# A change to a kernel

A Trainium2 kernel in raw Bass. Each change is traced through the code before it is run; then its result is given, and at the end why.

## The inputs

From the reference program:

~~~python
D_MODEL = 1024
BATCH = 1
SEQ = 256
DEPTH = 1
MEM_LEN = 256
D_MIX = D_MODEL
SSD_DIM = D_MIX // 2
SSD_HEAD_DIM = 64
SSD_HEADS = SSD_DIM // SSD_HEAD_DIM
SSD_GROUPS = 2
SSD_STATE = 64
CONV_K = 4
CHUNK = 128
SB_DIM = D_MIX - SSD_DIM
SB_HEAD_DIM = 64
SB_HEADS = SB_DIM // SB_HEAD_DIM
Q_BLOCK = 128
XA_HEADS = 4
XA_HEAD_DIM = 128
XA_DIM = XA_HEADS * XA_HEAD_DIM
D_FF = 4 * D_MODEL
EPS = 1e-5
GN = SSD_GROUPS * SSD_STATE
CONV_DIM = SSD_DIM + 2 * GN
IN_DIM = SSD_DIM + CONV_DIM + SSD_HEADS + 3 * SB_DIM
DEPTH_2 = 2
N_MIXERS = 2
N_CONV_LAYERS = (DEPTH_2 + N_MIXERS - 1) // N_MIXERS
N_NSA_LAYERS = DEPTH_2 // N_MIXERS
CONV_WIDTH = 31
N_HEADS = 16
HEAD_DIM = 64
N_KV = 4
GROUP = N_HEADS // N_KV
ROT_DIM = HEAD_DIM // 4
ROPE_THETA = 500000.0
CMP_LEN = 32
CMP_STRIDE = 16
CMP_HIDDEN = 256
SEL_LEN = 64
SEL_TOPK = 16
WINDOW = 512
D_FF_2 = 2816
FFN_CONV_WIDTH = 3
EPS_2 = 1e-6
PROJ_SIZES = (N_HEADS * HEAD_DIM,) + (N_KV * HEAD_DIM,) * 6 + (3 * N_HEADS,)
def setup_inputs(seed=0):
    out = dict(first_inputs(seed))
    for name, value in second_inputs(seed + 1).items():
        if name != "x":
            out[name + "_2"] = value
    return out
def setup_inputs(seed=0):
    import zlib
    import numpy as np
    out = dict(_drawn_inputs(seed))
    spreads = {}
    factors = {'conv_b': 3.416,
     'ssd_norm_g': 4.237,
     'sb_norm_g': 4.076,
     'norm_xa_g': 8.0,
     'norm_mem_g': 8.0,
     'norm_ff_g': 3.09,
     'conv_b_pw1_2': 3.88,
     'conv_ln_b_2': 4.075,
     'nsa_q_norm_2': 8.0,
     'nsa_kc_norm_2': 8.0,
     'nsa_ks_norm_2': 8.0,
     'nsa_kw_norm_2': 8.0,
     'nsa_pe_k_2': 8.0,
     'ffn_b_dw_2': 4.377}
    for name, (base, spread) in spreads.items():
        noise = np.random.default_rng([zlib.crc32(name.encode()), seed]).standard_normal(out[name].shape)
        drawn = base * np.exp(spread * noise) if base else spread * noise
        out[name] = __import__('jax').numpy.asarray(drawn.astype(out[name].dtype))
    for name, factor in factors.items():
        out[name] = (out[name] * factor).astype(out[name].dtype)
    return out
~~~

## The kernel

This version passes the check below. Parts that the changes do not touch are left out, as marked.

~~~python
from contextlib import ExitStack
import numpy as np
import concourse.bass as bass
from concourse import mybir
P = 128
T = 256
TT = T // P
D = 1024
KD = D // P
CH = 1024
RAW = 6
SPL = 4
# ... lines 13 to 48 left out
CONSTS = [("ident", 128), ("neg_ones", 128), ("neg_upto", 128), ("tri", 128), ("strict", 128),
          ("block_ones", 128), ("rope", 128), ("neg_causal", 128), ("cmp_neg", 32), ("cmp_01", 32),
          ("v_mask", 128), ("ident2", 64), ("cos", T), ("sin", T)]
# ... lines 52 to 64 left out
NORMS = ["mix", "mem", "ssd", "sb", "xa", "ff", "final", "mix2_0", "ln", "ffn2_0", "mix2_1", "ffn2_1"]
NORM = {n: i for i, n in enumerate(NORMS)}
NORM_DIM = {"ssd": 512, "sb": 512}
SQ_COUNT = {"ssd": 4, "sb": 4}
SQ_BASE = {}
_n = 0
for _name in NORMS:
    SQ_BASE[_name] = _n
# ... lines 73 to 80 left out
def program(nc, x_d, mem_d, stream_d, vec_d, const_d, small_d, out_d):
    stack = ExitStack()
    with stack:
        def sb(name, shape, dt=F32, where=stack):
            return where.enter_context(nc.sbuf_tensor(name, shape, dt))
        sems = {}
        def sem(name):
            if name not in sems:
                sems[name] = stack.enter_context(nc.semaphore(name))
            return sems[name]
# ... lines 91 to 93 left out
        SQ = sb("SQ", [P, KD, T])
# ... lines 95 to 101 left out
        LNV = sb("LNV", [P, T])
        RS = sb("RS", [P, T])
        RS2 = sb("RS2", [P, T])
        SSUM = sb("SSUM", [P, T])
        ONES = sb("ONES", [P, P])
        EPS = sb("EPS", [P, 2])
# ... lines 108 to 124 left out
        CE = SQ[:, 4:6, :].rearrange("p k (h l) -> p (k h) l", h=2)
        MM = (A["MM0"], ABC[:, 1])
        SEG = (CV[:, 0:4, :].rearrange("p k (h l) -> p (k h) l", h=2),
               XP.rearrange("p k t -> p (k t)")[:, 0:1024].rearrange("p (h l) -> p h l", h=8))
        EA = ABC[:, 0]
        XC = MEM[:, 4:8, :].rearrange("p k t -> p (k t)").rearrange("p (a n) -> p a n", a=2)
        XCD = CV[:, 4:6, :].rearrange("p k t -> p (k t)")
        CBM, ACL, DS, DSX = (A[n] for n in ("CBM", "ACL", "DS", "DSX"))
        ST = SQ[:, 7]
        SBE = MEM[:, 0:4, :].rearrange("p k t -> p (k t)").rearrange("p (a n) -> p a n", a=2)
        SBP = MEM[:, 4:8, :].rearrange("p k t -> p (k t)").rearrange("p (a n) -> p a n", a=2)
# ... lines 136 to 142 stand in the diff
                   ("TA", [P, 2, T], F32), ("AP_", [P, 2, T + 2], F32), ("CA", [P, 2, T], F32),
                   ("SA", [P, 2, T], F32), ("VA", [P, 2, T], F32)])
        GU, UH, UL, TA, APD, CA, SA, VA = (C[n] for n in ("GU", "UH", "UL", "TA", "AP_", "CA", "SA", "VA"))
        E = group([("HS", [P, 6, 2, T], F32),
                   ("QN", [P, 8, T], F32), ("QP", [P, 8, T], F32), ("KN", [P, 2, T], F32), ("KZ", [P, 2, 4, T], F32),
                   ("KCV", [P, 4, T], F32), ("CBUF", [P, 2, 4, T], F32),
                   ("NV", [P, TT, 512 + 64], F32), ("GT", [P, TT, 48], F32),
                   ("ZF", [P, 2, 16, 60], F32),
# ... lines 151 to 156 left out
        big = stack.enter_context(nc.psum_tensor("big", [P, 4, 512], F32))
        mis = stack.enter_context(nc.psum_tensor("mis", [P, 2, 512], F32))
# ... lines 159 to 163 left out
        sq_ready, nps_ready, rstd_ready = sem("sq_ready"), sem("nps_ready"), sem("rstd_ready")
        dve_chain, act_chain, pool_chain = sem("dve_chain"), sem("act_chain"), sem("pool_chain")
        def vec(name, i=0):
            return VEC[:, VCOL[name] + i:VCOL[name] + i + 1]
        def con(name, a=0, b=None):
            w = dict(CONSTS)[name]
            return CON[:, CCOL[name] + a:CCOL[name] + (w if b is None else b)]
# ... lines 171 to 185 left out
        class Chain:
            def __init__(self, eng, sem_):
                self.eng, self.sem, self.base, self.k, self.turn, self.per = eng, sem_, 0, 0, None, 0
            def add(self, ins):
                self.k += 1
                ins.then_inc(self.sem, 1)
                return self.value()
# ... lines 193 to 195 left out
            def link(self, ins):
                self.eng.wait_ge(self.sem, self.add(ins))
# ... lines 198 to 206 left out
        class Splitter:
# ... lines 208 to 213 left out
            def in_loop(self, turn, per_turn, cs):
                self.one(turn, per_turn, cs)
# ... lines 216 to 219 left out
        XSTAT = DSX[:, :].rearrange("p (s a t) -> p s a t", s=3, a=2)
# ... lines 221 to 238 left out
        def XO(h):
            return (big[:, 3, 0:T], mis[:, 1, 0:T])[h % 2]
# ... lines 241 to 262 left out
        def pe_nsa(pe, tile, token_major, three, rstd_columns, chunk_ready, acc_ready):
            def head_sums(n):
# ... lines 265 to 268 left out
                pe.matmul(mis[:, 0, 0:w], con("block_ones"), SH[:, n % 2, 0:w], start=True, stop=True,
                          skip_group_check=True).then_inc(sem("hn_ps"), 1)
            def rotate(n):
# ... lines 272 to 275 left out
                pe.matmul(mis[:, 1, 0:T], con("rope"), x, start=True, stop=True,
# ... lines 277 to 303 left out
            def turn_hidden():
                pe.wait_ge(sem("h1t_done"), 2)
                for i in range(4):
                    ins = pe.transpose(big[:, 0, P * i:P * i + 60], H1T[0:60, i // 2, P * (i % 2):P * (i % 2) + P],
                                       con("ident")[0:60, 0:60])
# ... lines 309 to 417 left out
        def act_nsa(act, ch, sp, rstd):
            link = ch.link
            def square(n, ready):
                act.wait_ge(acc_free, ready)
                act.activation(SH[:, n % 2], QR[:, n % 2], ACT.Square).then_inc(sem("hsq_done"), 1)
            def head_rstd(n):
# ... lines 424 to 428 left out
                act.activation(RH[:, n % 2, 0:w], LH[:, n % 2, 0:w], ACT.Exp, scale=-0.5).then_inc(sem("hrs_done"), 1)
# ... lines 430 to 441 left out
            def z_high(kv):
                act.wait_ge(sem("zf_done"), kv + 1)
                act.activation(ZH[:, kv], ZF[:, kv], ACT.Copy).then_inc(sem("zh_done"), 1)
            for n in range(NORMED + 1):
# ... lines 446 to 452 left out
                if n == 4:
                    z_high(1)
                    act.wait_ge(sem("gate_done2"), 1)
                    act.activation(GT[:, :, :], GT[:, :, :], ACT.Exp, scale=-1.0).then_inc(sem("gate_exp"), 1)
                if n == 5:
                    sp.to(START["nsa_q2"] + AHEAD)
                    for kv in range(2):
                        act.wait_ge(acc_free, TILE["ck_w1"] + kv + 1)
                        act.activation(HE[0:60, kv], H1T[0:60, kv], ACT.Exp, scale=-1.0).then_inc(sem("h1_exp"), 1)
            act.wait_ge(sem("kc_copied"), 1)
            act.activation(SH[:, NORMED % 2, 0:60], KC[:, :], ACT.Square).then_inc(sem("hsq_done"), 1)
# ... lines 464 to 466 left out
            act.activation(SC[:, :, 0:N_CMP], SC[:, :, 0:N_CMP], ACT.Exp).then_inc(sem("sc_exp"), 1)
            sp.to(START["nsa_out"] + AHEAD)
            for i in range(N_HEADS2 + 3):
                if 1 <= i <= N_HEADS2:
# ... lines 471 to 473 left out
                    act.activation(PT[:, (i - 1) % 2, 0, :], mis[:, 0, 0:384], ACT.Copy).then_inc(sem("at_pt_act"), 1)
                if i < N_HEADS2:
# ... lines 476 to 478 left out
                    for br in range(2):
                        for tt, (a, b) in enumerate(((0, P), (P, P + T))):
                            ins = act.activation(PP[:, i % 2, br, a:b], big[:, 2 * (i % 2) + br, a:b], ACT.Exp,
                                                 bias=RM3[:, i % 2, br, tt:tt + 1],
# ... lines 483 to 486 left out
                if i == 1:
                    act.wait_ge(sem("pct_ps"), 1)
                    act.activation(PCT.rearrange("p s t -> p (s t)"), acc[:, 1, :], ACT.Copy).then_inc(sem("pct_done"), 1)
                if i >= 4 and i % 2 == 0:
                    j = (i - 4) // 2
                    act.wait_ge(sem("at_pair"), j + 1)
                    act.activation(YH[:, j], acc[:, 1, 0:T], ACT.Copy).then_inc(yh_ready, 1)
        def dve_nsa(dve, ch, sp, used, scaled, rstd_done):
# ... lines 495 to 497 left out
            dve.tensor_copy(NCR[:, :], con("neg_causal")).then_inc(sem("consts_rounded"), 1)
# ... lines 499 to 508 left out
            def rotated(n):
# ... lines 510 to 515 left out
                dve.tensor_tensor(T2[:, n % 2], mis[:, 1, 0:T], con("sin"), ALU.mult).then_inc(sem("hrot_read"), 1)
                if n < 4:
                    dve.wait_ge(sem("hrot_read"), n + 1)
                    dve.wait_ge(sem("kz_zero"), 1)
                    for e in range(2):
                        h = slice(64 * e, 64 * e + 64)
                        dve.tensor_tensor(KZ[h, e, n], T1[h, n % 2], T2[h, n % 2], ALU.add).then_inc(sem("kz_done"), 1)
            def positions(kv):
# ... lines 524 to 530 left out
                dve.wait_ge(dve_chain, last)
                dve.sem_inc(sem("zf_done"), 1)
            def z_low(kv):
                dve.wait_ge(sem("zh_done"), kv + 1)
                dve.tensor_tensor(ZL[:, kv], ZF[:, kv], ZH[:, kv].bitcast(F32), ALU.subtract).then_inc(sem("zl_done"), 1)
            def gate_inputs():
# ... lines 537 to 542 left out
                dve.wait_ge(dve_chain, last)
# ... lines 544 to 554 left out
            def hidden_turned():
# ... lines 556 to 564 left out
                dve.wait_ge(dve_chain, last)
                dve.sem_inc(sem("hrep_done"), 1)
            def compressed():
# ... lines 568 to 570 left out
                dve.tensor_tensor(VB[:, :, :], big[:, 1, 0:T].rearrange("p (s d) -> p s d", s=2),
                                  con("v_mask").unsqueeze(1).broadcast_to([P, 2, P]), ALU.mult).then_inc(sem("vb_done"), 1)
# ... lines 573 to 644 left out
            for i in range(N_HEADS2 + 3):
# ... lines 646 to 656 left out
                if 1 <= i <= N_HEADS2:
# ... lines 658 to 664 left out
                    dve.tensor_copy(PT[:, hh % 2, 1, :], mis[:, 1, 0:384]).then_inc(sem("at_pt_dve"), 1)
                    dve.wait_ge(dve_chain, inverse)
# ... lines 667 to 669 left out
                if 2 <= i <= N_HEADS2 + 1:
# ... lines 671 to 673 left out
                    if i > N_HEADS2:
                        dve.wait_ge(dve_chain, scales)
# ... lines 676 to 679 left out
                if i >= 4 and i % 2 == 0:
                    j = (i - 4) // 2
                    dve.wait_ge(yh_ready, Y_BASE["nsa"] + j + 1)
                    dve.tensor_tensor(YL[:, j], acc[:, 1, 0:T], YH[:, j].bitcast(F32), ALU.subtract).then_inc(yl_ready, 1)
                if 2 <= i <= N_HEADS2 + 1:
# ... lines 685 to 688 left out
                    dve.tensor_tensor(OT[:, j % 2, :, 64 * e:64 * e + 64], ob[:, 0], ob[:, 1],
                                      ALU.add).then_inc(sem("at_ot"), 1)
        def pool_nsa(pool):
            pool.memset(KZ[:, :, :, :], 0.0).then_inc(sem("kz_zero"), 1)
            for n in range(4, NORMED):
                pool.wait_ge(sem("hrot_read"), n + 1)
                pool.tensor_tensor(QP[:, n - 4], T1[:, n % 2], T2[:, n % 2], ALU.add).then_inc(sem("hp_done"), 1)
# ... lines 696 to 725 left out
        def _(pe):
# ... lines 727 to 735 left out
            def sum_square(name, k):
                n = SQ_COUNT.get(name, 8)
                pe.wait_ge(sq_ready, SQ_BASE[name] + k + 1)
                ins = pe.matmul(mis[:, 0, 0:T], ONES[:, :], SQ[:, k], start=k == 0, stop=k == n - 1,
                                skip_group_check=True)
                if k == n - 1:
                    ins.then_inc(nps_ready, 1)
            def sum_squares(name):
                for k in range(SQ_COUNT.get(name, 8)):
                    sum_square(name, k)
            def summed_squares(name):
                pe.wait_ge(sem("ssum_ready"), SUMMED.index(name) + 1)
                pe.matmul(mis[:, 0, 0:T], ONES[:, :], SSUM[:, :], start=True, stop=True,
                          skip_group_check=True).then_inc(nps_ready, 1)
            def rstd_columns(out, name):
                pe.wait_ge(rstd_ready, NORM[name] + 1)
# ... lines 752 to 794 left out
            for j in range(6):
                c = START["xbc"] + j
                tile(c, j, XH, XL, base=xl0 if j == 0 else None, first=j < 2, norm="mix" if j == 0 else None)
                if j == 3:
                    pe.wait_ge(sem("const_loaded"), 16)
                    rstd_columns(mis[:, 1, 16:18], "mix")
                    sum_squares("mem")
# ... lines 802 to 806 left out
            for tt in range(TT):
                for k in range(KD):
                    ins = pe.matmul(mis[:, 1, tt * 8:tt * 8 + 8], G[:, k, tt * P:tt * P + P],
# ... lines 810 to 815 left out
            for c in range(TT):
                for j in range(4):
                    ins = pe.transpose(big[:, c, j * P:j * P + P], XB[:, j, c * P:c * P + P], con("ident"))
# ... lines 819 to 825 left out
            pe.transpose(big[:, 3, 256:384], XB[:, 4, 0:P], con("ident")).then_inc(sem("bt_ps"), 1)
# ... lines 827 to 829 left out
            for c in range(TT):
                pe.matmul(mis[:, 1, 32 + 8 * c:40 + 8 * c], con("tri"), AN[:, c, :], start=True, stop=True,
                          skip_group_check=True)
            pe.matmul(mis[:, 1, 48:56], ONES[:, :], AN[:, 0, :], start=True, stop=True,
# ... lines 834 to 836 left out
            for c in range(TT):
                for h in range(8):
                    ins = pe.matmul(big[:, 2 * c + h // 4, (h % 4) * P:(h % 4 + 1) * P], ABC[:, c, h, :], con("tri"),
# ... lines 840 to 843 left out
            for g in range(2):
                ins = pe.matmul(mis[64 * g:64 * g + 64, 0, 0:256], BT[:, 64 * g:64 * g + 64],
# ... lines 846 to 873 left out
            def later(h):
                pe.wait_ge(sem("sb_sp"), h + 1)
                z, s = big[:, h % 2, :], SBP[:, h % 2, :]
                pe.matmul(z[:, 0:T], con("neg_upto"), s[:, 0:T], start=False, stop=True, skip_group_check=True)
                pe.matmul(z[:, P:T], con("neg_ones"), s[:, T:T + P], start=False, stop=True, skip_group_check=True)
                pe.matmul(z[:, T:T + P], con("neg_upto"), s[:, T:T + P], start=False, stop=True,
# ... lines 880 to 889 left out
            for i in range(SB_HEADS + 2):
# ... lines 891 to 900 left out
                if i == 3:
                    sum_squares("ssd")
            sum_squares("sb")
# ... lines 904 to 913 left out
            def xa_turn(h):
# ... lines 915 to 917 left out
                for m in range(2):
                    for tt in range(TT):
                        ins = pe.transpose(big[:, 2, m * T + tt * P:m * T + tt * P + P],
                                           SEG_P(h)[:, tt, m * P:m * P + P], con("ident"))
# ... lines 922 to 979 left out
            sum_squares("final")
# ... lines 981 to 983 left out
                         norm="mix2_0" if i == 0 else None)
            def taps(p):
                pe.wait_ge(sem("up_ready"), 2 * p + 2)
                pe.wait_ge(sem("diagonals"), p + 1)
                if p >= 2:
                    pe.wait_ge(sem("cx_whole"), 2 * p - 2)
                halves = [(r, c, slice(64 * r, 64 * r + 64), slice(64 * c, 64 * c + 64)) for r in range(2) for c in range(2)]
                for i in range(PE_TAPS):
# ... lines 992 to 1005 stand in the diff
            gated(1)
            for p in range(4):
                if p < 3:
# ... lines 1009 to 1020 stand in the diff
                C0, T0 = START[f"ffn{i}"], TILE[f"ffn{i}"]
                base_u = FF_TILES + i * UP_TILES
                tile(C0, T0, XH, XL, base=(xl_ready, 8 * PREP[f"ffn2_{i}"]))
                summed_squares(f"ffn2_{i}")
                tile(C0 + 1, T0 + 1, XH, XL)
                def step(c, tl, uc, cs, ts, us, first):
                    tile(c, tl, XH, XL, slot=cs % SPL, bank=ts % 2)
                    tile(c + 1, tl + 1, XH, XL, slot=(cs + 1) % SPL, bank=(ts + 1) % 2)
                    pe.wait_ge(u_low, uc)
                    wide(c + 2, (cs + 2) % SPL, us % 2, first, False)
                for t, js in turns_of_up(pe):
                    cs, ts, us = C0 + 3 * js - 1, T0 + 2 * js, base_u + js
                    step(plus(t, 12, cs), plus(t, 8, ts), plus(t, 4, us), cs, ts, js - 1, js == 1)
# ... lines 1034 to 1042 left out
        def _(act):
            ch = Chain(act, act_chain)
            link = ch.link
            def high(turn, per, cs):
                act.wait_ge(raw_loaded[cs % RAW], plus(turn, 16 * per // RAW, 16 * (cs // RAW + 1)))
                if cs >= SPL:
                    act.wait_ge(w_used, plus(turn, per, cs - SPL + 1))
                act.activation(WH[:, cs % SPL], WR[:, cs % RAW], ACT.Copy).then_inc(w_high, 1)
            sp = Splitter(high)
            def prep_one(name, k):
                act.wait_ge(gx_ready, 8 * PREP[name] + k + 1)
                act.activation(XH[:, k], G[:, k], ACT.Copy).then_inc(xh_ready, 1)
                act.activation(SQ[:, k], X[:, k], ACT.Square).then_inc(sq_ready, 1)
# ... lines 1056 to 1058 left out
            def rstd(name, out):
                act.wait_ge(nps_ready, NORM[name] + 1)
                e = EPS[:, int(NORM[name] > NORM["final"]):int(NORM[name] > NORM["final"]) + 1]
                link(act.activation(LNV[:, :], mis[:, 0, 0:T], ACT.Ln, bias=e, scale=1.0 / NORM_DIM.get(name, D)))
                act.activation(out[:, :], LNV[:, :], ACT.Exp, scale=-0.5).then_inc(rstd_ready, 1)
            def y_high(stage, k):
                act.wait_ge(gy_ready, GY_BASE[stage] + k + 1)
                act.activation(YH[:, k], GY[:, k], ACT.Copy).then_inc(yh_ready, 1)
            act.preload_act_table_set("natural_log_exp_and_others")
# ... lines 1068 to 1071 left out
            rstd("mix", RS)
            link(act.activation(EAL[:, :], VEC[:, VCOL["a_log"]:VCOL["a_log"] + 8], ACT.Exp))
            sp.to(4)
            act.wait_ge(sem("mem_loaded"), 16)
            for k in range(KD):
                act.activation(SQ[:, k], MEM[:, k], ACT.Square).then_inc(sq_ready, 1)
            sp.to(4 + AHEAD)
            rstd("mem", RS2)
# ... lines 1080 to 1089 left out
            act.preload_act_table_set("natural_log_exp_and_others")
            act.wait_ge(sem("dtr_done"), 1)
            link(act.activation(DTE[:, :, :], DTE[:, :, :], ACT.Exp))
            act.activation(DTE[:, :, :], DTE[:, :, :], ACT.Ln, bias=1.0).then_inc(sem("dte_done"), 1)
            sp.to(START["mem_k"] + 2 + AHEAD)
            act.wait_ge(sem("ds_in"), 1)
            act.activation(DS[:, :], DS[:, :], ACT.Exp).then_inc(sem("ds_done"), 1)
            act.wait_ge(sem("seg_ps"), 2)
            act.activation(EA[:, :, :], big[:, 2:4, :].rearrange("p a (h l) -> p (a h) l", h=4),
                           ACT.Exp).then_inc(sem("ea_done"), 1)
            for c in range(TT):
                act.wait_ge(sem("seg_done"), 8 * c + 8)
                act.activation(SEG[c], SEG[c], ACT.Exp).then_inc(sem("seg_exp"), 1)
                sp.to(START["mem_k"] + 3 + c + AHEAD)
            def sb_soft(h):
# ... lines 1105 to 1107 left out
                link(act.activation(e, e, ACT.Exp, scale=-1.0))
                act.activation(e, e, ACT.Ln, bias=1.0).then_inc(sem("sb_ln"), 1)
            def sb_exp(h):
                act.wait_ge(sem("sb_arg"), h + 1)
                w = SBW[:, h % 2, 0:384]
                act.activation(w, w, ACT.Exp).then_inc(sem("sb_we"), 1)
            for i in range(SB_HEADS + 1):
# ... lines 1115 to 1119 left out
                if i == 1:
                    for p in range(4):
                        act.wait_ge(sem("ys_done"), p + 1)
                        act.activation(SQ[:, p], YS(p), ACT.Square).then_inc(sq_ready, 1)
                if i == 4:
                    rstd("ssd", RS2)
            for k in range(4):
                y_high("mixer", k)
            for p in range(4):
                act.wait_ge(sem("os_done"), p + 1)
                act.activation(SQ[:, p], OS[:, p], ACT.Square).then_inc(sq_ready, 1)
            rstd("sb", RS2)
# ... lines 1132 to 1137 left out
            rstd("xa", RS)
            def xa_exp(h):
                act.wait_ge(sem("xa_nm"), h + 1)
                for tt in range(TT):
                    ch.add(act.activation(SEG_P(h)[:, tt, :], big[:, h % 2, tt * T:tt * T + T], ACT.Exp,
                                          bias=XSTAT[:, 0, h % 2, tt:tt + 1], accum_out=XSTAT[:, 1, h % 2, tt:tt + 1]))
                act.wait_ge(act_chain, ch.value())
                act.sem_inc(sem("xa_p"), 1)
            for i in range(XA_HEADS + 3):
# ... lines 1147 to 1150 left out
                if 2 <= i <= XA_HEADS + 1:
                    h = i - 2
                    act.wait_ge(sem("xa_t"), h + 1)
                    act.activation(XPT(h).rearrange("p m t -> p (m t)"), big[:, 2, :],
                                   ACT.Copy).then_inc(sem("xa_pt"), 1)
                if i >= 3:
                    h = i - 3
                    act.wait_ge(sem("xa_o"), h + 1)
                    act.activation(YH[:, h], XO(h), ACT.Copy).then_inc(yh_ready, 1)
# ... lines 1160 to 1164 left out
            def u_split(turn, per, us):
                act.wait_ge(gu_ready, plus(turn, per, us + 1))
                act.activation(UH[:, us % 2], GU[:, us % 2], ACT.Copy).then_inc(u_high, 1)
            C0 = START["ff"]
            sp.to(C0 + 1 + AHEAD)
            rstd("ff", RS)
# ... lines 1171 to 1182 left out
                u_split(0, 0, j)
                sp.to(C0 + 2 * j + 1 + AHEAD)
            sp.to(START["pw1"] + AHEAD)
            for k in range(KD):
                if k % 2 == 0:
                    act.wait_ge(sem("x_res"), k // 2 + 1)
                act.activation(SQ[:, k], X[:, k], ACT.Square).then_inc(sq_ready, 1)
            rstd("final", RS2)
            prep("mix2_0")
# ... lines 1192 to 1198 stand in the diff
            for j in range(8):
                sp.to(C0 + 2 * j + 1 + AHEAD)
                act.wait_ge(acc_free, TILE["pw1"] + 2 * j + 1)
                act.activation(SG[:, j % 2], SG[:, j % 2], ACT.Sigmoid,
                               bias=vec("b_pw1", 2 * j)).then_inc(sem("gate_done"), 1)
# ... lines 1204 to 1215 stand in the diff
                if k >= 1:
                    act.wait_ge(act_chain, silu - 1)
                    act.activation(YH[:, k - 1], GY[:, k - 1], ACT.Copy).then_inc(yh_ready, 1)
            act.wait_ge(act_chain, silu)
            act.activation(YH[:, KD - 1], GY[:, KD - 1], ACT.Copy).then_inc(yh_ready, 1)
            for j in range(KD):
                sp.to(START["pw2"] + j + 1 + AHEAD)
                prep_one("ffn2_0", j)
            def ffn(i):
# ... lines 1225 to 1230 left out
                act.preload_act_table_set("natural_log_exp_and_others")
                rstd(f"ffn2_{i}", RS)
# ... lines 1233 to 1235 left out
                for t, js in turns_of_up(act):
                    cs = C0 + 3 * js - 1
                    if isinstance(t, int):
                        sp.to(cs + 2 + AHEAD)
                        silu(0, js)
                        u_split(0, 0, base_u + js)
                        sp.to(cs + 3 + AHEAD)
                    else:
                        sp.in_loop(t, 12, cs + 3)
                        sp.in_loop(t, 12, cs + 4)
                        silu(t, js)
                        u_split(t, 4, base_u + js)
                        sp.in_loop(t, 12, cs + 5)
# ... lines 1249 to 1253 left out
            act_nsa(act, ch, sp, rstd)
# ... lines 1255 to 1259 left out
        def _(dve):
            ch = Chain(dve, dve_chain)
            link = ch.link
            def low(turn, per, cs):
                dve.wait_ge(w_high, plus(turn, per, cs + 1))
                dve.tensor_tensor(WL[:, cs % SPL], WR[:, cs % RAW], WH[:, cs % SPL].bitcast(F32),
                                  ALU.subtract).then_inc(w_low, 1)
# ... lines 1267 to 1277 left out
            def add_square(name, k, before=[0]):
                if k == 0:
                    return
                dve.wait_ge(sq_ready, SQ_BASE[name] + k + 1)
                if k > 1:
                    dve.wait_ge(dve_chain, before[0])
                ins = dve.tensor_tensor(SSUM[:, :], SQ[:, 0] if k == 1 else SSUM[:, :], SQ[:, k], ALU.add)
                if k < KD - 1:
                    before[0] = ch.add(ins)
                else:
                    ins.then_inc(sem("ssum_ready"), 1)
            def residual(ts, k, name):
                link(dve.tensor_tensor(X[:, k], acc[:, ts % 2, 0:T], X[:, k], ALU.add))
# ... lines 1291 to 1296 left out
            def rstd_done(name):
                dve.wait_ge(rstd_ready, NORM[name] + 1)
# ... lines 1299 to 1308 left out
            def conv_in(j):
                x = lambda i: XP[:, j, i:i + T]
                w = lambda i: vec("conv_w", 4 * j + i)
                link(dve.tensor_scalar(CV[:, j], x(0), w(0), vec("conv_b", j), ALU.mult, ALU.add))
                for i in range(1, 4):
                    ins = dve.scalar_tensor_tensor(CV[:, j], x(i), w(i), CV[:, j], ALU.mult, ALU.add)
# ... lines 1315 to 1330 left out
            for k in range(KD):
                dve.scalar_tensor_tensor(GY[:, k], MEM[:, k], vec("mem_g", k), RS2[:, :], ALU.mult,
# ... lines 1333 to 1341 left out
            link(dve.tensor_copy(RST[:, :], mis[:, 1, 16:18]))
# ... lines 1343 to 1353 left out
            for tt in range(TT):
                ins = dve.scalar_tensor_tensor(DTR[:, tt], mis[:, 1, tt * 8:tt * 8 + 8], RST[:, tt:tt + 1],
                                               VEC[:, VCOL["dt_bias"]:VCOL["dt_bias"] + 8], ALU.mult, ALU.add)
# ... lines 1357 to 1361 left out
            link(dve.scalar_tensor_tensor(DT[:, :, :], DTR[:, :, :], 0.0, DTE[:, :, :], ALU.max, ALU.add))
# ... lines 1363 to 1381 left out
            dve.tensor_tensor(CBM.rearrange("p (c g) s -> p g c s", c=2),
                              big[:, 2:4, 0:T].rearrange("p g (c s) -> p g c s", c=2),
                              con("tri").unsqueeze(1).unsqueeze(1).broadcast_to([P, 2, 2, P]),
                              ALU.mult).then_inc(sem("xs_read"), 1)
            dve.wait_ge(sem("acl_ps"), 1)
            link(dve.tensor_copy(ACL[:, :, :], mis[:, 1, 32:56].rearrange("p (c h) -> p c h", c=3)))
            dve.tensor_tensor(DS[:, :], ACL[:, 2, :], ACL[:, 0, :], ALU.subtract).then_inc(sem("ds_in"), 1)
# ... lines 1389 to 1393 left out
            for c in range(TT):
# ... lines 1395 to 1397 left out
                for h in range(8):
                    dve.tensor_scalar(SEG[c][:, h, :], big[:, 2 * c + h // 4, (h % 4) * P:(h % 4 + 1) * P],
                                      ACL[:, c, h:h + 1], 0.0, ALU.subtract, ALU.min).then_inc(sem("seg_done"), 1)
# ... lines 1401 to 1412 left out
            dve.tensor_copy(ST[:, :], mis[:, 0, 0:256]).then_inc(sem("ce_done"), 1)
            dve.wait_ge(sem("y_ps"), 1)
            dve.wait_ge(sem("z_silu"), 1)
            for p in range(4):
                link(dve.scalar_tensor_tensor(XP[:, p, 0:T], XB[:, p], vec("d_skip", p),
                                              big[:, 2 + p // 2, (p % 2) * T:(p % 2) * T + T], ALU.mult, ALU.add))
# ... lines 1419 to 1423 left out
            strict = con("strict").unsqueeze(1).broadcast_to([P, 2, P])
# ... lines 1425 to 1437 left out
            for i in range(SB_HEADS + 1):
# ... lines 1439 to 1441 left out
                if i < SB_HEADS:
                    dve.wait_ge(sem("sb_ln"), i + 1)
                    s = SBP[:, i % 2, :]
                    link(dve.scalar_tensor_tensor(s[:, 0:384], big[:, i % 2, 0:384], 0.0, SBE[:, i % 2, 0:384],
                                                  ALU.max, ALU.add))
# ... lines 1447 to 1455 left out
                if i == 5:
                    rstd_done("ssd")
                    for k in range(4):
                        dve.scalar_tensor_tensor(GY[:, k], YS(k), vec("ssd_g", k), RS2[:, :], ALU.mult,
# ... lines 1460 to 1462 left out
            for k in range(4):
                dve.scalar_tensor_tensor(GY[:, 4 + k], OS[:, k], vec("sb_g", k), RS2[:, :], ALU.mult,
# ... lines 1465 to 1469 left out
            for i in range(XA_HEADS + 3):
# ... lines 1471 to 1488 left out
                if i >= 3:
                    h = i - 3
                    dve.wait_ge(yh_ready, Y_BASE["xa"] + h + 1)
                    dve.tensor_tensor(YL[:, h], XO(h), YH[:, h].bitcast(F32),
                                      ALU.subtract).then_inc(yl_ready, 1)
# ... lines 1494 to 1528 left out
            def add_wide(c, ready=None, norm=None):
                used(c)
                for b in range(4):
                    x = X[:, 2 * b:2 * b + 2, :].rearrange("p k t -> p (k t)")
                    link(dve.tensor_tensor(x, big[:, b, :], x, ALU.add))
# ... lines 1534 to 1540 left out
            for k in range(KD):
                link(dve.scalar_tensor_tensor(X[:, k], X[:, k], vec("final_g", k), RS2[:, :], ALU.mult, ALU.mult))
# ... lines 1543 to 1554 left out
            def gated(j):
                dve.wait_ge(acc_free, TILE["pw1"] + 2 * j + 2)
                dve.wait_ge(sem("gate_done"), j + 1)
                dve.scalar_tensor_tensor(UPAD[:, j, CONV_W - 1:], AT[:, j % 2], vec("b_pw1", 2 * j + 1), SG[:, j % 2],
                                         ALU.add, ALU.mult).then_inc(sem("up_ready"), 1)
            own = CONV_W - PE_TAPS
            tapped = [0, 0]
            def taps(p, first, stop):
                for m in range(first, stop):
                    c, n = m // own, m % own
                    j, i = 2 * p + c, PE_TAPS + m % own
                    x, w, o = UPAD[:, j, i:i + T], vec("w_dw", CONV_W * j + i), CD[:, p % 2, c, n % 2]
                    if n == 0:
                        dve.wait_ge(sem("up_ready"), j + 1)
                        if p >= 2:
                            dve.wait_ge(sem("taps_ps"), p - 1)
                        tapped[0] = ch.add(dve.tensor_scalar(o, x, w, vec("b_dw", j), ALU.mult, ALU.add))
                    elif n == 1:
                        tapped[1] = ch.add(dve.tensor_scalar(o, x, w, None, ALU.mult))
                    else:
                        dve.wait_ge(dve_chain, tapped[n % 2])
                        ins = dve.scalar_tensor_tensor(o, x, w, o, ALU.mult, ALU.add)
                        if n < own - 2:
                            tapped[n % 2] = ch.add(ins)
                        else:
                            ins.then_inc(sem("part_done"), 1)
            for p in range(5):
# ... lines 1582 to 1587 left out
                    gated(2 * p)
                if p >= 1:
                    taps(p - 1, 3, 6)
                if p < 4:
                    gate_half(2 * p + 1)
                if p >= 1:
                    taps(p - 1, 6, 9)
                if p < 4:
                    value_half(2 * p + 1)
# ... lines 1597 to 1609 stand in the diff
                link(dve.scalar_tensor_tensor(X[:, j], acc[:, t % 2, 0:T], vec("b_pw2", j), X[:, j], ALU.add, ALU.add))
                dve.sem_inc(acc_free, 1)
                gx("ffn2_0", j)
                if j > 0:
                    add_square("ffn2_0", j - 1)
                sp.to(START["pw2"] + j + 1 + AHEAD)
            add_square("ffn2_0", KD - 1)
            def ffn(i):
                C0, T0 = START[f"ffn{i}"], TILE[f"ffn{i}"]
                base_u, base_s = FF_TILES + i * UP_TILES, i * UP_TILES
                def step(turn, js, ca):
# ... lines 1621 to 1631 left out
                    ch.link(dve.tensor_scalar(CA[:, s], APD[:, s, 0:T], w(0), w(3), ALU.mult, ALU.add))
                    ch.link(dve.scalar_tensor_tensor(CA[:, s], APD[:, s, 1:1 + T], w(1), CA[:, s], ALU.mult, ALU.add))
                    dve.scalar_tensor_tensor(CA[:, s], APD[:, s, 2:2 + T], w(2), CA[:, s], ALU.mult,
                                             ALU.add).then_inc(sem("fconv_done"), 1)
# ... lines 1636 to 1651 left out
                for t, js in turns_of_up(dve, ch, 8):
# ... lines 1653 to 1659 left out
            dve_nsa(dve, ch, sp, used, scaled, rstd_done)
# ... lines 1661 to 1667 left out
        def _(pool):
            def x_low(name, k):
                pool.wait_ge(xh_ready, 8 * PREP[name] + k + 1)
                pool.tensor_tensor(XL[:, k], G[:, k], XH[:, k].bitcast(F32), ALU.subtract).then_inc(xl_ready, 1)
            def y_low(stage, k):
                pool.wait_ge(yh_ready, Y_BASE[stage] + k + 1)
                pool.tensor_tensor(YL[:, k], GY[:, k], YH[:, k].bitcast(F32), ALU.subtract).then_inc(yl_ready, 1)
            def u_low_part(turn, per, us):
                pool.wait_ge(sem("u_high"), plus(turn, per, us + 1))
                pool.tensor_tensor(UL[:, us % 2], GU[:, us % 2], UH[:, us % 2].bitcast(F32),
                                   ALU.subtract).then_inc(sem("u_low"), 1)
            pool.memset(ONES[:, :], 1.0).then_inc(sem("ones_done"), 1)
            pool.memset(EPS[:, 0:1], EPS1).then_inc(sem("ones_done"), 1)
            pool.memset(EPS[:, 1:2], EPS2).then_inc(sem("ones_done"), 1)
# ... lines 1682 to 1703 left out
            for p in range(4):
                if p >= 2:
                    pool.wait_ge(sem("taps_ps"), p - 1)
                w = VEC[:, VCOL["w_dw"] + 2 * CONV_W * p:VCOL["w_dw"] + 2 * CONV_W * (p + 1)]
                w = w.rearrange("p (c i) -> p i c", c=2)[:, 0:PE_TAPS, :]
                for c in range(2):
                    ins = pool.tensor_tensor(DG[:, p % 2, :, c, :],
                                             con("ident2").unsqueeze(1).broadcast_to([P, PE_TAPS, 64]),
# ... lines 1712 to 1739 left out
def _constants():
# ... lines 1741 to 1757 left out
    parts = {
# ... lines 1759 to 1764 left out
        "ident2": np.concatenate([np.eye(64), np.eye(64)]), "cos": cos, "sin": sin,
    }
    return np.concatenate([np.asarray(parts[n], f) for n, _ in CONSTS], axis=1)
def kernel(**inputs):
# ... lines 1769 to 1793 left out
    values = np.stack([nsa[4].reshape(D, 4, 64), nsa[6].reshape(D, 4, 64)], axis=2).reshape(D, 512)
# ... lines 1795 to 1839 left out
    args = [nc.dram_tensor(n, x.shape, F32, kind="ExternalInput").ap() for n, x in arrays.items()]
    args.append(nc.dram_tensor("result_t", (P, KD, T), F32, kind="ExternalOutput").ap())
# ... lines 1842 to 1845 left out
~~~

## The check

Each version is built for the chip and then run in the instruction-level simulator with its race detector on. The run must end, and the outputs must be finite and agree with the reference within bounds. A version can fail by a data race, a semaphore race, a deadlock, NaN or inf, wrong values, a read of memory that it has not written, or a refusal by the build. The simulator fills memory that was never written with NaN and refuses most reads of bytes that still belong to an earlier tile.

## Change 1, to the kernel above

~~~diff
--- before.py
+++ after.py
@@ -136,7 +136,7 @@
         SBW = CV[:, 0:4, :].rearrange("p k t -> p (k t)").rearrange("p (a n) -> p a n", a=2)
         OS = QT
         B = group([("SG", [P, 2, T], F32), ("AT", [P, 2, T], F32), ("UP", [P, KD, T + CONV_W - 1], F32),
-                   ("CX", [P, KD, T], F32), ("CD", [P, 2, 2, 2, T], F32), ("MU", [P, T], F32),
+                   ("CX", [P, KD, T], F32), ("CD", [P, 2, 2, 2, T], F32), ("MU", [P, 3, T], F32),
                    ("DG", [P, 2, PE_TAPS, 2, 64], F32)])
         SG, AT, UPAD, CX, CD, MU, DG = (B[n] for n in ("SG", "AT", "UP", "CX", "CD", "MU", "DG"))
         C = group([("GU", [P, 2, T], F32), ("UH", [P, 2, T], F32R), ("UL", [P, 2, T], F32R),
@@ -992,14 +992,28 @@
                     for r, c, rs, cs in halves:
                         pe.matmul(big[cs, 2 * (p % 2) + r, 0:T], DG[rs, p % 2, i, c, :], UPAD[rs, 2 * p + c, i:i + T],
                                   start=i == 0, stop=False, skip_group_check=True)
+                if p == 1:
+                    for j in range(2):
+                        pe.wait_ge(sem("cx_whole"), j + 1)
+                        ins = pe.matmul(mis[:, 1, T:2 * T], ONES[:, :], CX[:, j], start=j == 0, stop=j == 1,
+                                        skip_group_check=True)
+                    ins.then_inc(sem("shift_ps"), 1)
                 pe.wait_ge(sem("part_done"), 4 * p + 4)
-                for a in range(2):
+                if p == 1:
+                    pe.wait_ge(sem("shift_done"), 1)
+                for a in range(2 if p == 0 else 3):
                     for r, c, rs, cs in halves:
-                        ins = pe.matmul(big[cs, 2 * (p % 2) + r, 0:T], con("ident2")[rs], CD[rs, p % 2, c, a],
-                                        start=False, stop=a == 1, skip_group_check=True)
+                        x = CD[rs, p % 2, c, a] if a < 2 else MU[rs, 0]
+                        ins = pe.matmul(big[cs, 2 * (p % 2) + r, 0:T], con("ident2")[rs], x, start=False,
+                                        stop=a == (1 if p == 0 else 2), skip_group_check=True)
                 ins.then_inc(sem("taps_ps"), 1)
             def sum_features(j):
-                pe.wait_ge(sem("cx_whole"), j + 1)
+                if j < 2:
+                    pe.wait_ge(sem("cx_shifted"), j + 1)
+                elif j < 6:
+                    pe.wait_ge(sem("cx_whole"), j + 1)
+                else:
+                    pe.wait_ge(sem("cx_last"), j - 5)
                 return pe.matmul(mis[:, 1, 0:T], ONES[:, :], CX[:, j], start=j == 0, stop=j == KD - 1,
                                  skip_group_check=True)
             gated(0)
@@ -1009,12 +1023,17 @@
                     gated(2 * p + 2)
                     gated(2 * p + 3)
                 taps(p)
-                if p >= 1:
-                    sum_features(2 * p - 2)
-                    sum_features(2 * p - 1)
+                if p >= 2:
+                    for j in (2 * p - 4, 2 * p - 3):
+                        sum_features(j)
+                        sum_square("ln", j)
+            for j in (4, 5):
+                sum_features(j)
+                sum_square("ln", j)
             sum_features(KD - 2)
             sum_features(KD - 1).then_inc(sem("mean_ps"), 1)
-            sum_squares("ln")
+            sum_square("ln", KD - 2)
+            sum_square("ln", KD - 1)
             for j in range(KD):
                 tile(START["pw2"] + j, TILE["pw2"] + j, YH, YL, base=(yl_ready, Y_BASE["pw2"]) if j == 0 else None)
             def ffn(i):
@@ -1192,7 +1211,10 @@
             def conv_out(p):
                 act.wait_ge(sem("taps_ps"), p + 1)
                 for r in range(2):
-                    act.activation(CX[:, 2 * p + r], big[:, 2 * (p % 2) + r, 0:T], ACT.Copy).then_inc(sem("cx_whole"), 1)
+                    if p < 3:
+                        act.activation(CX[:, 2 * p + r], big[:, 2 * (p % 2) + r, 0:T], ACT.Copy).then_inc(sem("cx_whole"), 1)
+                    if p > 0:
+                        act.activation(SQ[:, 2 * p + r], big[:, 2 * (p % 2) + r, 0:T], ACT.Square).then_inc(sq_ready, 1)
             C0 = START["pw1"]
             sp.to(C0 + 1 + AHEAD)
             rstd("mix2_0", RS)
@@ -1204,12 +1226,15 @@
                 sp.to(C0 + 2 * j + 2 + AHEAD)
                 if j % 2 == 1 and j >= 3:
                     conv_out((j - 3) // 2)
+                if j == 5:
+                    for r in range(2):
+                        act.wait_ge(sem("cx_shifted"), r + 1)
+                        act.activation(SQ[:, r], CX[:, r], ACT.Square).then_inc(sq_ready, 1)
+            act.preload_act_table_set("natural_log_exp_and_others")
             conv_out(3)
-            act.preload_act_table_set("natural_log_exp_and_others")
-            for k in range(KD):
-                act.wait_ge(sem("cx_centred"), k + 1)
-                act.activation(SQ[:, k], CX[:, k], ACT.Square).then_inc(sq_ready, 1)
-            rstd("ln", RS2)
+            act.wait_ge(sem("var_done"), 1)
+            link(act.activation(LNV[:, :], MU[:, 2], ACT.Ln, bias=EPS[:, 1:2]))
+            act.activation(RS2[:, :], LNV[:, :], ACT.Exp, scale=-0.5).then_inc(rstd_ready, 1)
             for k in range(KD):
                 act.wait_ge(gy_ready, GY_BASE["pw2"] + k + 1)
                 silu = ch.add(act.activation(GY[:, k], GY[:, k], ACT.Silu, bias=vec("ln_b", k), scale=vec("ln_g", k)))
@@ -1597,13 +1622,33 @@
                     gated(2 * p + 1)
                 if p >= 1:
                     taps(p - 1, 9, 2 * own)
+                if p == 2:
+                    dve.wait_ge(sem("shift_ps"), 1)
+                    dve.tensor_scalar(MU[:, 0], mis[:, 1, T:2 * T], -1.0 / (2 * P), None,
+                                      ALU.mult).then_inc(sem("shift_done"), 1)
+                    dve.wait_ge(sem("shift_done"), 1)
+                    for j in range(2):
+                        dve.tensor_tensor(CX[:, j], CX[:, j], MU[:, 0], ALU.add).then_inc(sem("cx_shifted"), 1)
+            dve.wait_ge(sem("taps_ps"), 4)
+            for r in range(2):
+                dve.tensor_copy(CX[:, 6 + r], big[:, 2 + r, 0:T]).then_inc(sem("cx_last"), 1)
             dve.wait_ge(sem("mean_ps"), 1)
-            link(dve.tensor_scalar(MU[:, :], mis[:, 1, 0:T], 1.0 / D, None, ALU.mult))
-            for k in range(KD):
-                dve.tensor_tensor(CX[:, k], CX[:, k], MU[:, :], ALU.subtract).then_inc(sem("cx_centred"), 1)
+            link(dve.tensor_scalar(MU[:, 1], mis[:, 1, 0:T], 1.0 / D, None, ALU.mult))
+            link(dve.tensor_tensor(MU[:, 0], MU[:, 1], MU[:, 1], ALU.mult))
+            dve.wait_ge(nps_ready, NORM["ln"] + 1)
+            dve.scalar_tensor_tensor(MU[:, 2], mis[:, 0, 0:T], 1.0 / D, MU[:, 0], ALU.mult,
+                                     ALU.subtract).then_inc(sem("var_done"), 1)
+            def centred(k):
+                if k < 6:
+                    dve.wait_ge(sem("cx_whole"), k + 1)
+                return ch.add(dve.tensor_tensor(CX[:, k], CX[:, k], MU[:, 1], ALU.subtract))
+            left = [centred(k) for k in range(3)]
             rstd_done("ln")
             for k in range(KD):
+                dve.wait_ge(dve_chain, left[k])
                 dve.tensor_tensor(GY[:, k], CX[:, k], RS2[:, :], ALU.mult).then_inc(gy_ready, 1)
+                if k + 3 < KD:
+                    left.append(centred(k + 3))
             for j in range(KD):
                 used(START["pw2"] + j)
                 t = TILE["pw2"] + j
~~~

### Trace

1. Hunks in order.
 - `MU` grows from [P, T] to [P, 3, T].
 - PE `taps(1)` sums CX 0 and 1 into `mis[:, 1, T:2T]` (`shift_ps`). From p=1 on, a third matmul adds `MU[rs, 0]` into the `big` banks after `shift_done`.
 - `sum_features` waits on `cx_shifted`, `cx_whole` or `cx_last`; `sum_square("ln", j)` is interleaved with it.
 - ACT `conv_out` copies CX only for p<3 and squares `big` into SQ for p>0. At j==5 it squares CX 0 and 1. `rstd("ln")` becomes an Ln/Exp on `MU[:, 2]`.
 - DVE makes the shift, adds it to CX 0 and 1, copies CX 6 and 7 from `big[:, 2]` and `big[:, 3]`, forms the variance, and centres in a pipeline.

2. `MU` adds 2 x 256 x 4 = 2048 bytes per partition inside `group`. The group's total is left out, so no sum can be formed.

3. Arithmetic of the shift. Two blocks of 128 rows are summed, and the factor is -1/(2*128). ONES gives the same column sum on every partition, so `MU[rs, 0]` through `con("ident2")[rs]` lands the same row on either half. p=1, 2 and 3 receive it in PSUM; CX 0 and 1 receive it by the DVE add. All eight blocks are therefore shifted equally. The variance E[x²]-mean² and the subtraction of the shifted mean both cancel the shift. Stop flags are a==1 for p=0 and a==2 otherwise, matching the loop lengths.

4. Does the shift group disturb the mean group in the same bank? The shift sum ends before `shift_ps`. DVE reads it and increments `shift_done`, and PE waits for that in `taps(1)`. `sum_features(0)` first writes `mis[:, 1, 0:T]` after `taps(2)`. No overlap in time, so its start flag erases nothing needed. `sum_square` works in the other bank, `mis[:, 0]`.

5. Can the new waits form a cycle? PE `taps(1)` needs `cx_whole` 2, from `conv_out(0)` at ACT j=3, which needs only `taps_ps` 1. DVE, at the end of iteration p=2, has issued the taps giving `part_done` 8, then waits `shift_ps`, which PE sends before waiting `part_done`. DVE gives `shift_done`; PE finishes and gives `taps_ps` 2. ACT at j=5 passes `conv_out(1)`, then sees `cx_shifted` 2. DVE's `gated(5)` needed `gate_done` 6, issued earlier in that same ACT trip. No cycle in the printed lines.

6. Order of `sq_ready`. ACT issues squares for k=2, 3 first (base+1, base+2), then 0, 1 (base+3, base+4). PE `sum_square("ln", 0)` waits only for base+1, which the square of block 2 meets. Can PE read SQ 0 early? It does so after `taps(2)`, which waits `part_done` 12. The last of those increments lies in DVE `taps(2, 9, 2 * own)`, after `gated(7)`, which waits `gate_done` 8. That is ACT's sigmoid of j=7, queued behind the squares of j=5. The Trainium skill calls the ScalarE queue strict FIFO, so the squares precede it. The mismatch is covered by that chain. For k=2 and 3 the waits base+3 and base+4 lie past their own increments; 4 to 7 match exactly.

7. Bank reuse. PE `taps(3)` overwrites `big[:, 2]` and `big[:, 3]` after `cx_whole` 4, yet the square of block 3 reads `big[:, 3]` after the CX copy that gives 4. Is that square protected? PE's earlier `sum_square("ln", 1)` waits base+2, exactly the square of block 3. Closed. For `taps(2)`, p=0 had no squares and `cx_whole` 2 covers both copies.

8. The tail of the convolution, p=3. ACT:
 `act.wait_ge(sem("taps_ps"), p + 1)` with p=3, then `act.activation(SQ[:, 2 * p + r], big[:, 2 * (p % 2) + r, 0:T], ACT.Square)`.
 That is a wait for 4, then reads of `big[:, 2, 0:256]` and `big[:, 3, 0:256]`. DVE:
 `dve.wait_ge(sem("taps_ps"), 4)`, then `dve.tensor_copy(CX[:, 6 + r], big[:, 2 + r, 0:T])`.
 That also waits for 4 and reads the same two banks in the same r order, over all 128 partitions. Each r covers one 2 KiB bank, so all four quadrants coincide.

9. Does anything order the two engines there? ACT's squares there increment `sq_ready`; DVE waits on neither their increments nor a value derived from them before the copies. DVE increments `cx_last`, which only PE waits on. ACT's next wait is `var_done`, after its squares. The ACT table preload sits before `conv_out(3)`, so both engines may already stand at the same semaphore when PE raises it. Before the change ACT alone read these banks, and later consumers used CX in SBUF.

10. Do two reads matter? The Trainium skill's page "PSUM — Partial Sum Buffer" says ScalarE-read with VectorE-read on one bank and quadrant raises `PSUM_COLLISION`, even with no write, and the colliding reads mostly return wrong data. The check counts a PSUM bank conflict among data races. Here no semaphore separates the reads, and their starts hang on the same increment. Steps 8 and 9 therefore describe an unordered bank access.

11. Remaining tail. DVE writes `MU[:, 1]` after `mean_ps`, linked. `MU[:, 0]` is overwritten only then, after PE's last read in `taps(3)`. `MU[:, 2]` waits `nps_ready` and gives `var_done`, with one PSUM input. ACT uses `EPS[:, 1:2]`, and the Ln is linked before Exp. `rstd_ready` still rises once for "ln".

12. Centring. `centred(6)` and `centred(7)` read DVE's own copies, which PE saw through `cx_last` before `mean_ps`. `centred(0)` rewrites CX 0 after `nps_ready`, so ACT's square and PE's sums are over. `left[k]` is filled three ahead: at k=0 it holds 3 entries, at k=4 it gains entry 7, at k=7 it is full. Each GY multiply waits its chain value.

13. Weighing. Values, waits and buffer lifetimes hold in the printed lines. The one unclosed place is the simultaneous ACT and DVE read of `big` banks 2 and 3 after `taps_ps` 4. The two reads are unordered on every run, before any output is written. The expected failure is a PSUM bank conflict; the remaining doubt is whether the detector reports read against read.

Verdict before the run: it fails with a data race (chance of passing: 36 in 100).

### Result

The version failed with a data race.

~~~text
PsumBankConflict: PSUM bank conflict (core 0): Activation READ(big) and the earlier DVE READ(big) both use PSUM bank 4, partitions 0-31, and nothing orders them: the earlier instruction is DVE instruction #572 and engine Activation is only synchronized with DVE instructions through #571.
Prior Instruction I-9194 : DVE TensorCopy wait:S[taps_ps]>=4 out=[dt.float32@CX_set+1536:[[2048, 128], [1, 256]]] in=[dt.float32@big_set+1024:[[2048, 128], [1, 256]]]  update:S[cx_last]++1
Current Instruction I-7218 : ACT Activation wait:S[taps_ps]>=4 out=[dt.float32@SQ_set+1536:[[2048, 128], [1, 256]]] in=[dt.float32@big_set+1024:[[2048, 128], [1, 256]], 0, 1, 0] func=ActivationFunctionType.Square  update:S[sq_ready]++1
~~~

## Trying a fix

Steps 8 to 10 found this fault. DVE #572 is the r=0 copy into `CX[:, 6]` (CX+1536), the Activation is the square into `SQ[:, 6]`; both read `big[:, 2]` (big+1024, bank 4) after `taps_ps` 4. Each copy must follow its block's square, at `sq_ready` base+7 and base+8.

~~~diff
--- before.py
+++ after.py
@@ -1632,4 +1632,5 @@
             dve.wait_ge(sem("taps_ps"), 4)
             for r in range(2):
+                dve.wait_ge(sq_ready, SQ_BASE["ln"] + 7 + r)
                 dve.tensor_copy(CX[:, 6 + r], big[:, 2 + r, 0:T]).then_inc(sem("cx_last"), 1)
             dve.wait_ge(sem("mean_ps"), 1)
~~~

ACT issues the "ln" squares as 2, 3, 0, 1, 4, 5, 6, 7, so base+7 and base+8 mark the squares of banks 2 and 3, and each copy then reads an idle bank. ACT needs only `taps_ps` 4 for them and waits for `var_done` later, so no cycle arises. What remains is a second fault behind the first, or the E[x²] minus mean² variance missing the bounds; neither shows in the printed lines. Chance of passing: 85 in 100.

The patched version passed the check.

The run confirms that ordering each copy after its square removes the conflict; the patched version was not run on a chip. It cures the fault. "Each copy must follow its block's square" is too strong: the opposite order, guarded by `cx_last`, would also separate the reads. DVE gives up copying bank 2 during ACT's first square; that copy may still overlap the square of bank 3. The printed lines show no other place to mend.

## Why change 1 failed

The rule that decides the case is in the message, and the Trainium skill's "PSUM — Partial Sum Buffer" states it too: two engines may not use one bank and quadrant at once, reads against reads included. Before the change only ACT read these banks at the tail, and DVE took the blocks from CX in SBUF.

A chip would be harmed when the reads overlap: the page measured the collision error and mostly wrong read data for this pairing. Both reads start on one increment, so overlap is likely.

The trace in hindsight. Steps 8 to 10 decided it, and they hold: same wait value, same banks in the same order, no semaphore between the reads. The recount of `sq_ready` in step 6 (blocks 2, 3, 0, 1 as base+1 to base+4, then 4 to 7 in order) also holds, and the repair rests on it. The doubt left in step 13, whether read against read is reported, is settled: it is. The patched version keeps the arithmetic, the shift handshake and the out-of-order squares of steps 3 to 7, so the closures there agree with its pass, which also answers the forecast's worry about the variance. Step 2 rested on a left-out `group` total; both runs got past the build.

To carry over. When a change lets a second engine access a PSUM bank that another engine accesses in the same 32-partition quadrant, check that the two accesses are ordered, reads against reads included; both waiting on the producer's semaphore does not order them.
